# A change to a kernel

A Trainium2 kernel in Tile. Each change is traced through the code before it is run; then its result is given, and at the end why.

## The inputs

From the reference program:

~~~python
D_MODEL = 2048
BATCH = 1
SEQ = 256
DEPTH = 2
N_MIXERS = 2
N_S5 = (DEPTH + 1) // 2
N_CONV = DEPTH // 2
S5_GROUP = 16
S5_GROUPS = D_MODEL // S5_GROUP
S5_STATE = 64
S5_CHUNK = 128
DT_MIN = 1e-3
DT_MAX = 1e-1
CONV_WIDTH = 31
D_FF = ((8 * D_MODEL + 3 * 256 - 1) // (3 * 256)) * 256
ALPHA = (2 * DEPTH) ** 0.25
BETA = (8 * DEPTH) ** -0.25
LN_EPS = 1e-5
N_MOD = 6
kernel_name = 'hybrid_s5_conformer_conv_deepnorm_adaln'
_drawn_inputs = setup_inputs
def setup_inputs(seed: int = 0) -> dict:
    key = jax.random.key(seed)
    ks = jax.random.split(key, 24)
    f32 = jnp.float32
    D, G, P, I, F, W = D_MODEL, S5_GROUPS, S5_STATE, S5_GROUP, D_FF, CONV_WIDTH
    nrm = lambda k, shape, s: jax.random.normal(k, shape, f32) * s
    n_idx = jnp.arange(P, dtype=f32)
    return {
        'x': nrm(ks[0], (BATCH, SEQ, D), 1.0),
        'c': nrm(ks[1], (BATCH, D), 1.0),
        'ada_w': nrm(ks[2], (DEPTH, D, N_MOD * D), 0.1 * D ** -0.5),
        'ada_b': nrm(ks[3], (DEPTH, N_MOD * D), 0.01),
        'ln_g': 1.0 + nrm(ks[4], (DEPTH, 2, D), 0.01),
        'ln_b': nrm(ks[5], (DEPTH, 2, D), 0.01),
        's5_lam_re': -0.5 + nrm(ks[6], (N_S5, G, P), 0.01),
        's5_lam_im': math.pi * n_idx + nrm(ks[7], (N_S5, G, P), 0.01),
        's5_log_dt': jax.random.uniform(ks[8], (N_S5, G), f32, math.log(DT_MIN), math.log(DT_MAX)),
        's5_b_re': nrm(ks[9], (N_S5, G, P, I), (2 * I) ** -0.5),
        's5_b_im': nrm(ks[10], (N_S5, G, P, I), (2 * I) ** -0.5),
        's5_c_re': nrm(ks[11], (N_S5, G, I, P), (2 * P) ** -0.5),
        's5_c_im': nrm(ks[12], (N_S5, G, I, P), (2 * P) ** -0.5),
        's5_d': nrm(ks[13], (N_S5, D), 1.0),
        's5_w_glu': nrm(ks[14], (N_S5, D, 2 * D), BETA * D ** -0.5),
        'cv_w_pw1': nrm(ks[15], (N_CONV, D, 2 * D), D ** -0.5),
        'cv_w_dw': nrm(ks[16], (N_CONV, W, D), W ** -0.5),
        'cv_b_dw': nrm(ks[17], (N_CONV, D), 0.01),
        'cv_norm_g': 1.0 + nrm(ks[18], (N_CONV, D), 0.01),
        'cv_norm_b': nrm(ks[19], (N_CONV, D), 0.01),
        'cv_w_pw2': nrm(ks[20], (N_CONV, D, D), BETA * D ** -0.5),
        'ffn_w_gu': nrm(ks[21], (DEPTH, D, 2 * F), D ** -0.5),
        'ffn_w_down': nrm(ks[22], (DEPTH, F, D), BETA * F ** -0.5),
    }
def setup_inputs(seed=0):
    import zlib
    import numpy as np
    out = dict(_drawn_inputs(seed))
    spreads = {}
    factors = {'ada_b': 6.92,
     'ln_g': 2.769,
     'ln_b': 2.701,
     's5_lam_re': 64.0,
     's5_lam_im': 64.0,
     's5_log_dt': 64.0,
     's5_b_re': 64.0,
     's5_b_im': 64.0,
     's5_c_re': 64.0,
     's5_c_im': 64.0,
     'cv_b_dw': 8.0,
     'cv_norm_g': 64.0,
     'cv_norm_b': 64.0}
    for name, (base, spread) in spreads.items():
        noise = np.random.default_rng([zlib.crc32(name.encode()), seed]).standard_normal(out[name].shape)
        drawn = base * np.exp(spread * noise) if base else spread * noise
        out[name] = __import__('jax').numpy.asarray(drawn.astype(out[name].dtype))
    for name, factor in factors.items():
        out[name] = (out[name] * factor).astype(out[name].dtype)
    return out
~~~

## The kernel

This version passes the check below. Parts that the changes do not touch are left out, as marked.

~~~python
import math
from contextlib import ExitStack
import numpy as np
import concourse.bass as bass
import concourse.tile as tile
from concourse import mybir
from concourse.masks import make_identity
from concourse._compat import with_exitstack
F32 = mybir.dt.float32
F32R = mybir.dt.float32r
I32 = mybir.dt.int32
AF = mybir.ActivationFunctionType
ALU = mybir.AluOpType
ADD, SUB, MUL = ALU.add, ALU.subtract, ALU.mult
PSUM = bass.MemoryType.PSUM
P = 128
D = 2048
NCH = D // P
SEQ = 256
# ... lines 20 to 22 left out
CONV_G = 8
# ... lines 24 to 26 left out
EW = SEQ + 2
NS = 64
GI = 16
NPAIR = 64
# ... lines 31 to 34 left out
def _pi_pieces(bits, count):
    rest, pieces = math.pi / 2, []
    for _ in range(count):
# ... lines 38 to 40 left out
        pieces.append(p)
# ... lines 42 to 44 left out
class Ops:
    def __init__(self, nc, eng, pool, name="ops"):
        self.nc, self.e, self.pool, self.n, self.name = nc, eng, pool, 0, name
# ... lines 48 to 50 left out
        return self.pool.tile(list(shape), dtype, tag=self.name + tag if tag else name, name=name, bufs=bufs or 1)
    def ts(self, out, a, s1, op0, s2=None, op1=None):
        if op1 is None:
            self.e.tensor_scalar(out=out, in0=a, scalar1=s1, scalar2=None, op0=op0)
        else:
            self.e.tensor_scalar(out=out, in0=a, scalar1=s1, scalar2=s2, op0=op0, op1=op1)
# ... lines 57 to 63 stand in the diff
        u = self.tmp(k.shape, I32, tag="exp8")
        self.ts(u, t.bitcast(I32), 23, ALU.logical_shift_left)
        return u.bitcast(F32)
    def exp(self, out, x):
        sh = x.shape
# ... lines 69 to 71 left out
        self.ts(kf, kf, MAGIC, SUB)
        self.stt(r, kf, -0.693359375, xc, MUL, ADD)
        self.stt(r, kf, 2.12194440e-4, r, MUL, ADD)
        self.tt(z, r, r, MUL)
        self.ts(p, r, 1.9875691500e-4, MUL)
        for c in (1.3981999507e-3, 8.3334519073e-3, 4.1665795894e-2, 1.6666665459e-1):
            self.stt(p, p, c, r, ADD, MUL)
        self.stt(p, p, 5.0000001201e-1, z, ADD, MUL)
# ... lines 80 to 82 left out
        self.ts(k1, k1, MAGIC, SUB)
# ... lines 84 to 86 left out
    def sincos(self, s_out, c_out, x):
        sh = x.shape
        m, kf, r, z, sp, cp = (self.tmp(sh) for _ in range(6))
# ... lines 90 to 126 left out
class S5:
    def __init__(self, tc, const, ident, psum, psum_tag, psum2):
        self.psum2 = psum2
        self.tc, self.nc, self.ident = tc, tc.nc, ident
        self.psum, self.ptag = psum, psum_tag
        self.keep_ctx, self.work_ctx, self.mats_ctx = ExitStack(), ExitStack(), ExitStack()
        self.keep = self.keep_ctx.enter_context(tc.tile_pool(name="s5keep", bufs=1))
        self.cm = self.keep.tile([P, 4, NPAIR, GI], F32, name="cm")
        self.sel = self.keep.tile([P, 4, 2, 32], F32, name="sel")
        for q in range(4):
            p = 2 * (q % 2) + q // 2
            self.nc.vector.tensor_copy(out=self.sel[:, q], in_=bc(ident[:, 32 * p:32 * p + 32], 1, 2))
        self.fold = self.keep.tile([P, 32], F32, name="fold")
        for q in range(1, 4):
            self.nc.gpsimd.tensor_tensor(
                out=self.fold, in0=ident[:, 0:32] if q == 1 else self.fold, in1=ident[:, 32 * q:32 * q + 32], op=ADD)
        self.ap = const.tile([P, 2, NPAIR], F32, name="ap")
        self.qm, self.tq = {}, {}
        w = self.mats_ctx.enter_context(tc.tile_pool(name="s5mats", bufs=1, side="right"))
        self.mb = [w.tile([P, 2, 4, 2, 2, GI], F32, name=f"mb{i}") for i in range(2)]
        self.mc = [w.tile([P, 6, 4, 2, GI], F32, name=f"mc{i}") for i in range(2)]
        self.lz = [w.tile([P, 2, 2, P], F32, name=f"lz{i}") for i in range(2)]
        self.bd = [w.tile([P, P], F32, name=f"bd{i}") for i in range(2)]
        self.dd = [w.tile([P, P], F32, name=f"dd{i}") for i in range(2)]
        self.rh = [w.tile([P, 4, 2, HALF], F32, name=f"rho{i}") for i in range(2)]
        for i in range(2):
            for m in (self.mb, self.mc, self.bd, self.rh):
                self.nc.gpsimd.memset(m[i], 0.0)
# ... lines 155 to 201 left out
    def prep(self, pp):
# ... lines 203 to 219 left out
        wt = keep.tile([P, 8, 2, NPAIR], F32, name="wt")
        self.wt, self.half = wt[:, 1:], wt[:, 0]
# ... lines 222 to 252 left out
    def matrices(self, q, engines):
        nc, keep = self.nc, self.keep
        sl = slice(16 * q, 16 * q + 16)
        _, cfr, cfi, ar, ai = (bc(self.par[:, i, sl], 2, GI) for i in range(5))
# ... lines 257 to 284 left out
    def double(self, t, w, j, xt, yt, npair, v):
        n = 1 << j
        src = t[:, :, :, 0:n]
        if n == 1:
            src, xs, ys = t[:, :, :, 0], xt[:, :, :, 0], yt[:, :, :, 0]
            f = [bc(w[:, r, :], 1, 2) for r in range(2)]
        else:
            xs, ys = xt[:, :, :, 0:n], yt[:, :, :, 0:n]
# ... lines 293 to 296 left out
        for out, a, b, op in parts:
            last = v.tensor_tensor(out=out, in0=a, in1=b, op=op)
        return last
    def tables(self, ct, behind=()):
# ... lines 301 to 303 left out
        lo = 4 * (ct % 4)
        order = ExitStack()
# ... lines 306 to 313 left out
        order = ExitStack()
# ... lines 315 to 334 left out
        nc.scalar.copy(out=self.lz[ct % 2].rearrange("p h r b -> p (h r b)"), in_=bb)
# ... lines 336 to 349 left out
        for r_, end in ((0, False), (1, True)):
# ... lines 351 to 413 left out
):
    nc = tc.nc
    const = ctx.enter_context(tc.tile_pool(name="const", bufs=1))
    rawp = ctx.enter_context(tc.tile_pool(name="raw", bufs=4))
# ... lines 418 to 446 left out
    s5 = S5(tc, const, ident, auxp, "aux", pin_ctx.enter_context(tc.tile_pool(name="pin", bufs=2, space=PSUM)))
# ... lines 448 to 455 left out
    X = const.tile([P, NCH, SEQ], F32, name="X")
    c_rep = const.tile([P, NCH, 32], F32, name="c_rep")
    mod1 = const.tile([P, 6, NCH], F32, name="mod1")
    h_all = const.tile([P, 2 * NCH * EW], F32R, name="h")
    c_act = const.tile([P, NCH], F32, name="c_act")
    nc.scalar.activation(out=c_act, in_=c_col, func=AF.Sigmoid)
    nc.vector.tensor_tensor(out=c_act, in0=c_act, in1=c_col, op=MUL)
    nc.vector.tensor_copy(out=c_rep, in_=bc(c_act, 2, 32))
    mod = [const.tile([P, 6, NCH], F32, name="mod0"), mod1]
# ... lines 465 to 472 stand in the diff
            eng.dma_start(r[:, :kn, at:at + n], src[k0 * P:(k0 + kn) * P, c0:c0 + n].rearrange("(k p) n -> p k n", p=P))
            at += n
        return r
    class Later:
        def __init__(self):
            self.now, self.todo = 0, []
        def put(self, units, fn):
            self.todo.append((self.now + units, fn))
        def tick(self):
# ... lines 482 to 484 left out
            for _, fn in due:
# ... lines 486 to 489 left out
    later, turning = Later(), Later()
    def queue_behind(instructions):
        st = ExitStack()
        for i in instructions:
            st.enter_context(tc.issue_after(i.ins))
# ... lines 495 to 505 stand in the diff
            if kk == NCH - 1:
                part = tp.tile([P, 528], F32, tag="adas", name="adas", bufs=1)[:, :512][:, :n]
                nc.scalar.copy(out=part, in_=acc)
            yield
        nb, ch = n // P, c0 // P
        tr = aux("adat")
        for b in range(nb):
            nc.tensor.transpose(tr[:, b * P:(b + 1) * P], part[:, b * P:(b + 1) * P], ident)
        sums = tr[:, 1:1 + nb]
        with queue_behind([s5.ready]):
            nc.vector.tensor_reduce(
                out=sums, in_=tr[:, :n].rearrange("p (b q r) -> p b q r", q=4, r=32)[:, :, :, 0], axis=mybir.AxisListType.X, op=ADD)
        nc.vector.scalar_tensor_tensor(
            out=mod[layer][:, j, ch:ch + nb], in0=sums, scalar=plus_one(j), in1=ab_col[layer][:, 16 * j + ch:16 * j + ch + nb], op0=ADD, op1=ADD)
    class AdaQueue:
        def __init__(self, parts):
            self.todo = [(l, j, b, k) for l, j, b in parts for k in range(NCH if b == 0 else NCH // 2)]
            self.credit = 0.0
            self.rate = 0.0
            self.hold = False
            self.due, self.behind = [], False
        def run(self, marks=()):
# ... lines 528 to 541 left out
        def step(self):
            if not self.todo:
                return lambda: None
            layer, j, b0, k = self.todo.pop(0)
            nb = 4 - b0
            rows, n = 4 // nb, 512 * nb
            r = rawp.tile([P, 4, 512], F32, tag="raw", name="rawa").rearrange("p a b -> p (a b)").rearrange("p (k n) -> p k n", n=n)
# ... lines 549 to 551 left out
        def add(self, layer, j, b0, k, r):
            nb = 4 - b0
            rows, n = 4 // nb, 512 * nb
            if k == 0:
                self.acc = sp_ada.tile([P, D], F32, tag="adaacc", name="adaacc")
            acc = self.acc[:, :n]
            for i in range(rows):
                kk = rows * k + i
                if kk == 0:
                    nc.vector.tensor_scalar(out=acc, in0=r[:, 0], scalar1=c_act[:, 0:1], scalar2=None, op0=MUL)
                else:
                    nc.vector.scalar_tensor_tensor(out=acc, in0=r[:, i], scalar=c_act[:, kk:kk + 1], in1=acc, op0=MUL, op1=ADD)
            if kk < NCH - 1:
                return
            h = 32 * nb
            def total():
                ps = auxp.tile([P, 512], F32, tag="ada", name="adar", bufs=1)
                for b in range(nb):
                    nc.tensor.matmul(ps[32 * b:32 * b + 32, :], ones[:, 0:32], acc[:, 512 * b:512 * b + 512], start=True, stop=True)
                part = tp.tile([P, 528], F32, tag="adas", name="adas", bufs=1)[:, :512]
                nc.scalar.copy(out=part[:h], in_=ps[:h])
                later.put(1, lambda: turned(part))
            def turned(part):
                tr = aux("adat")
                for b in range(4):
                    nc.tensor.transpose(tr[:, b * h:(b + 1) * h], part[:h, b * P:(b + 1) * P], ident[:h, :h])
                nc.vector.scalar_tensor_tensor(
                    out=mod[layer][:, j, 4 * b0:].rearrange("p (b c) -> p c b", c=4),
                    in0=tr[:, :4 * h].rearrange("p (c b r) -> p c b r", b=nb, r=32)[:, :, :, 0],
                    scalar=plus_one(j), in1=ab_col[layer][:, 16 * j + 4 * b0:16 * j + 16].rearrange("p (b c) -> p c b", c=4),
                    op0=ADD, op1=ADD)
            later.put(1, total)
    def inverse_std(v, y, hv, t):
# ... lines 585 to 588 left out
        v.stt(y, t, 1.5849, y, SUB, MUL)
        c = 1.5 ** 0.2
        v.tt(t, y, y, MUL)
        v.tt(t, t, hv, MUL)
        v.stt(hv, t, 5.0 * c ** 2 / 3.0, t, SUB, MUL)
# ... lines 594 to 600 stand in the diff
            for k in range(2):
                nc.tensor.matmul(b[:, :SEQ], ones_m, z[:, k], start=k == 0, stop=k == 1)
            self.shift = self.sp.tile([P, SEQ], F32, tag="lnshift", name="shift", bufs=1)
            nc.scalar.copy(out=self.shift, in_=b[:, :SEQ])
            self.move(z)
        def move(self, z):
            nc.vector.tensor_tensor(out=z, in0=z, in1=bc(self.shift, 1, z.shape[1]), op=SUB)
        def add(self, i, z):
            sq = self.sp.tile([P, 2, SEQ], F32, tag="lnsq", name="lnsq", bufs=2)
            if i == 7 and self.halves:
                self.tail = z, sq
                self.marks = [nc.scalar.activation(out=sq[:, k], in_=z[:, k], func=AF.Square) for k in range(2)]
                return
            nc.scalar.activation(out=sq, in_=z, func=AF.Square)
            s = self.s
            if i == 0:
                self.first = (z, sq)
                return
            a, b = self.first or (s[:, 0], s[:, 1])
            self.first = None
            nc.vector.tensor_tensor(out=s[:, 0], in0=a, in1=z, op=ADD)
            if i == 6 and self.halves:
                self.behind = [lambda: nc.vector.tensor_tensor(out=s[:, 1], in0=b, in1=sq, op=ADD),
                               lambda: nc.vector.tensor_tensor(out=s[:, :, 0], in0=s[:, :, 0], in1=s[:, :, 1], op=ADD)]
            elif i < 7:
                nc.vector.tensor_tensor(out=s[:, 1], in0=b, in1=sq, op=ADD)
            else:
                self.tail = [(64, sq[:, 0]), (64, sq[:, 1])]
# ... lines 629 to 633 left out
        def finish(self, fill=None):
            sp, s = self.sp, self.s
            b = aux("lnsum")
            for k in range(2):
                for q in range(4):
                    t = slice(64 * q, 64 * q + 64)
                    nc.tensor.matmul(b[32 * q:32 * q + 32, 0:P], ones[:, 0:32], s[:, :, k, t], start=k == 0, stop=False)
            for n, (o, a) in enumerate(self.tail):
                for q in range(4):
                    t = slice(64 * q, 64 * q + 64)
                    mm = nc.tensor.matmul(b[32 * q:32 * q + 32, o:o + 64], ones[:, 0:32], a[:, t], start=False, stop=n == len(self.tail) - 1)
            if fill:
                with queue_behind([mm]):
                    next(fill)
            t, hv = (sp.tile([P, 64], F32, tag=n, name=n, bufs=1) for n in ("lnt", "lnhv"))
            yr = sp.tile([P, 2, 64], F32, tag="lny", name="lny", bufs=1)
            y = yr[:, 0]
            v = Ops(nc, nc.vector, sp)
# ... lines 652 to 658 stand in the diff
                mm = nc.tensor.matmul(rv[:, :, 64 * q:64 * q + 64], row_of[:, q, :], yr, start=True, stop=True)
            if fill:
                with queue_behind([mm]):
                    next(fill)
            return r
    def normal(z, r):
        n = z.shape[1]
# ... lines 666 to 690 stand in the diff
            if not feed:
                later.tick()
                ada.tick()
# ... lines 694 to 700 stand in the diff
                if u == 0:
                    with queue_behind(w.marks):
                        feed.start()
                    next(feed.fill, None)
                    feed(0)
                later.tick()
                if u + 1 < len(units):
                    feed(u + 1)
            turning.tick()
            last = u == len(units) - 1
            if u in before:
                before[u]()
            for part in [(b,) for b in range(len(acc))] if last and not in_turn else (tuple(range(len(acc))),):
                order = [(w.hi, k, h) for k in range(kn) for h in range(2)] + [(w.lo, k, 0) for k in range(kn)]
                if last and in_turn:
# ... lines 716 to 721 stand in the diff
                    for bank in part:
                        if wide:
                            nc.tensor.matmul(
                                acc[bank].rearrange("p a b -> p (a b)"), x[:, bank * HALF:(bank + 1) * HALF], wt[:, k], start=first, stop=end)
                            continue
                        for i, m in enumerate(banks[bank]):
# ... lines 728 to 734 stand in the diff
        for k in range(2):
            for t in range(2):
                o = k * SEQ + t * HALF
                nc.tensor.transpose(b[:, o:o + HALF], u[t][:, c0 + k * P:c0 + (k + 1) * P], ident)
        then(b.rearrange("p (k n) -> p k n", n=SEQ))
    def split(src, hi, lo):
        a = nc.scalar.copy(out=hi, in_=src)
        return a, nc.vector.tensor_tensor(out=lo, in0=src, in1=hi.bitcast(F32), op=SUB)
    class Feed:
        def __init__(self, stats, make, fill):
            self.stats, self.make, self.fill = stats, make, fill
            self.marks = []
# ... lines 747 to 756 stand in the diff
        hg, hb = const2.tile([P, NCH], F32, name=name + "g"), const2.tile([P, NCH], F32, name=name + "b")
        nc.vector.tensor_tensor(out=hg, in0=g, in1=sc1, op=MUL)
        nc.vector.tensor_tensor(out=hb, in0=b, in1=sc1, op=MUL)
        nc.vector.tensor_tensor(out=hb, in0=hb, in1=sh, op=ADD)
        return hg, hb
    def scaled(name, v, f):
        t = const2.tile([P, NCH], F32, name=name)
        nc.vector.tensor_scalar(out=t, in0=v, scalar1=f, scalar2=None, op0=MUL)
        return t
    def affine(out_, in_, g, b):
        return nc.scalar.activation(out=out_, in_=in_, func=AF.Identity, scale=g, bias=b)
    class Entry:
        def __init__(self, sp, stats, raw, hg, hb, xg, xb):
            self.sp, self.stats, self.hg, self.hb, self.xg, self.xb = sp, stats, hg, hb, xg, xb
            raw = raw.rearrange("p (k a n) -> p k a n", a=2, n=EW)
            self.hi, self.lo = raw[:, :, 0], raw[:, :, 1]
            for j, v in enumerate((hg, hb)):
                nc.scalar.copy(out=self.hi[:, :, SEQ + j], in_=v)
                nc.vector.tensor_tensor(out=self.lo[:, :, SEQ + j], in0=v, in1=self.hi[:, :, SEQ + j].bitcast(F32), op=SUB)
        def split(self, i):
            for ch in (2 * i, 2 * i + 1):
                g, hi = self.hg[:, ch:ch + 1], self.hi[:, ch, 0:SEQ]
# ... lines 779 to 787 left out
        def make(self, u):
            for i in (2 * u, 2 * u + 1):
                s2 = slice(2 * i, 2 * i + 2)
                h = self.sp.tile([P, 2, SEQ], F32, tag="hf", name="hf", bufs=2)
                for k in range(2):
                    ch = 2 * i + k
                    affine(h[:, k], X[:, ch], self.hg[:, ch:ch + 1], self.hb[:, ch:ch + 1])
                last = split(h, hh[:, s2], hl[:, s2])
                later.put(9 + i, lambda i=i: self.back(i))
            return last
        def panel(self, wsrc, segs, ahead, wp, then):
            sp = self.sp
            acc = [accp.tile([P, 2, SEQ], F32, tag="acc", name="acc").rearrange("p a b -> p (a b)") for _ in range(2)]
            acc += [aux("acc"), auxp.tile([P, 512], F32, tag="ada", name="acc", bufs=1)]
            w = ready.pop(0)
            last = []
            for u in range(4):
                coming = Unit(wp, wsrc, 4 * u + 4, 4, segs) if u < 3 else None
                order = [(wt, k, xx) for wt, xx in ((w.hi, self.hi), (w.lo, self.hi), (w.hi, self.lo)) for k in range(4)]
# ... lines 807 to 832 left out
            def final():
                nonlocal last
                with queue_behind(newest.marks):
                    held_back[:] = last = self.make(3)
            def constants():
                held_back.clear()
                cols = sp.tile([P, 4, 2], F32, tag="ecol", name="ecol", bufs=1)
                ts = [sp.tile([P, 2, SEQ], F32, tag="sg", name="sg", bufs=2) for _ in range(2)]
                with queue_behind([*last, *newest.marks]):
# ... lines 842 to 846 left out
                then([(ts[m // 2][:, m % 2], cols[:, m, 1:2], ts[m // 2]) for m in range(4)])
            later.put(4, final)
            turning.put(4, constants)
    def entry_gated(a, b, sp):
        s = sp.tile([P, SEQ], F32, tag="h0", name="h0", bufs=1)
# ... lines 852 to 858 stand in the diff
            if stats and stats.behind:
                with queue_behind([done]):
                    stats.behind.pop(0)()
        if stats is None:
            return
        i, z = ch // 2, X[:, ch:ch + 2]
        if i == 0:
            later.put(1, lambda: stats.begin(z))
            later.put(1, lambda: stats.add(0, z))
            for p in range(1, 8):
# ... lines 869 to 874 stand in the diff
        segs = [(off, 256), (width + off, 256)]
        if entry:
            def from_entry(vs):
                for i in range(2):
                    entry_gated(vs[i], vs[2 + i], sp)
                then(vs[0][2])
            entry.panel(wsrc, segs, [(256, 256), (width + 256, 256)], kw["wp"], from_entry)
            ada.credit = -3.0
            return
        acc = gemm(wsrc, 0, NCH, segs, xh, banks=((0, 2), (1, 3)), wide=wide, **kw)
        t = sp.tile([P, 2, SEQ], F32, tag="sg", name="sg", bufs=2)
        for i, ab in enumerate(acc):
            nc.scalar.activation(out=t[:, i], in_=ab[:, 1], func=AF.Sigmoid)
            nc.vector.tensor_tensor(out=t[:, i], in0=ab[:, 0], in1=t[:, i], op=MUL)
        if wide:
            turning.put(2, lambda: turned([t[:, 0], t[:, 1]], 0, then))
        else:
            then(t)
    def add_later(ys, gt, ch, stats, sp):
        yt = [sp.tile([P, 2, SEQ], F32, tag="sg", name="yt", bufs=2).rearrange("p a b -> p (a b)") for _ in range(2)]
        nc.scalar.copy(out=yt[0], in_=ys[0].rearrange("p a b -> p (a b)"))
# ... lines 896 to 898 left out
    def gu_cols(f):
        return [(f * P, 256), (DFF + f * P, 256)]
    class Output:
        def __init__(self, sp, g):
            self.sp, self.g = sp, g
            self.banks, self.xg = {}, {}
        def start(self):
            raw = rawp.tile([P, 4, 512], F32, tag="raw", name="lng").rearrange("p a b -> p (a b)")[0:3]
# ... lines 907 to 917 left out
        def rows_hi_hi_lo(self, raw):
            gb, lo = self.gr, ident[0:3, 2:3]
            hi = self.sp.tile([3, 1], F32, tag="lom", name="lom", bufs=1)
# ... lines 921 to 926 left out
        def scale(self, i, tag):
# ... lines 928 to 934 left out
                    b = auxp.tile([P, 512], F32, tag="ada", name="out", bufs=1)
# ... lines 936 to 938 left out
                    b = accp.tile([P, 2, SEQ], F32, tag="acc", name="out").rearrange("p a b -> p (a b)")
# ... lines 940 to 948 left out
        def finish(self, stats):
# ... lines 950 to 953 left out
            with tc.manual_schedule(engines={mybir.EngineType.PE}):
                b = accp.tile([P, 2, SEQ], F32, tag="acc", name="lnsum").rearrange("p a b -> p (a b)")
# ... lines 956 to 961 left out
                hi = sp.tile([P, 2], F32R, tag="lnmh", name="lnmh", bufs=1)
# ... lines 963 to 988 left out
            made = None
            for n in (0, 1, 2, 3, 4, 5, 6, 7):
                t, q, cols = place(n)
                bk, o, std = self.bank(t, q), self.o[:, n], y[:, t:t + 1]
                with queue_behind([made] if made else []):
# ... lines 994 to 996 left out
                    else:
                        made = nc.vector.scalar_tensor_tensor(out=o, in0=bk, scalar=std, in1=self.b[:, cols], op0=MUL, op1=ADD)
# ... lines 999 to 1001 left out
    def ffn(layer, gt, stats, wp, sp, fp, entry, ahead=None, output=None, follow=None):
        f0, out = 0, None
        for part, nf in enumerate((24, 20)):
# ... lines 1005 to 1028 left out
            for q in range(4):
# ... lines 1030 to 1037 left out
                    acc = [accp.tile([P, 2, SEQ], F32, tag="acc", name="acc") for _ in range(2)]
                    alone = {"acc": acc + [aux("acc").rearrange("p (a b) -> p a b", b=SEQ)], "banks": ((0, 1), (2,), (3,)), "apart": True}
                ys = gemm(ffn_w_down[layer], f0, nf, [(512 * q, 512)], chunks(f2), wp, ahead=ahead if last else None, wide=not last, **alone)
                if alone:
                    ys = [ys[0], (ys[1][:, 0], ys[2][:, 0])]
# ... lines 1043 to 1053 left out
    hh, hl = h2[:, :, 0], h2[:, :, 1]
    xh = chunks(h2)
# ... lines 1056 to 1066 left out
        for _ in range(n):
# ... lines 1068 to 1082 left out
    for i, _ in enumerate(s5.turn_mats()):
# ... lines 1084 to 1088 left out
    for j, s5.ready in enumerate(s5.quarter(0, nc.vector)):
# ... lines 1090 to 1107 left out
        return nc.scalar.copy(out=hmod[:, :, :, sk], in_=b[:, 0:4 * n].rearrange("p (h j k) -> p h j k", h=2, j=2))
# ... lines 1109 to 1125 left out
    def gelu(ct, u, y):
        vv, uu = y, u.rearrange("p (t c) -> p t c", t=2)
        def first(behind):
            nc.scalar.activation(out=uu, in_=vv, func=AF.Square, scale=math.sqrt(0.044715))
        def second(behind):
# ... lines 1131 to 1133 left out
        def third(behind):
            g = w.tile([P, SEQ], F32, tag="gl", name="gl", bufs=1)
            with queue_behind(behind):
                last = nc.vector.tensor_tensor(out=g.rearrange("p (t c) -> p t c", t=2), in0=uu, in1=vv, op=MUL)
# ... lines 1138 to 1148 left out
    tabs, held, coming = {}, None, None
# ... lines 1150 to 1152 left out
    def start_dense():
        nonlocal const2, wp
        const2 = ctx.enter_context(tc.tile_pool(name="const2", bufs=1, reuse_waits="tile"))
        wp = mctx.enter_context(tc.tile_pool(name="w", bufs=2, reuse_waits="tile"))
# ... lines 1157 to 1167 left out
    with tc.manual_schedule(engines={mybir.EngineType.PE}):
# ... lines 1169 to 1171 left out
        coming = 0, u, s5.drive(0, uh)
        with queue_behind([s5.last]):
            s5.factors()
        for _ in mats:
            pass
        ada_units(plan[0])
        for ct in range(NCH - 1):
# ... lines 1179 to 1194 left out
            coming = ct + 1, u, s5.drive(ct + 1, uh)
# ... lines 1196 to 1210 left out
    accp = None
    def last_scan():
# ... lines 1213 to 1216 left out
        accp = ctx.enter_context(tc.tile_pool(name="acc", bufs=4, space=PSUM))
# ... lines 1218 to 1224 left out
    ada = AdaQueue([(0, 3, 2), (0, 4, 0), (0, 5, 0)] + [(1, j, 0) for j in range(5)] + [(1, 5, 2)])
# ... lines 1226 to 1261 left out
    with mctx:
        sp = mctx.enter_context(tc.tile_pool(name="s", bufs=1, reuse_waits="tile"))
        sp_ada = mctx.enter_context(tc.tile_pool(name="ada", bufs=1, reuse_waits="tile"))
        stats = Stats("ln00", sp)
        def enter(name, stats, i, k, raw, pairs):
            layer, j = (i, 3) if k == 0 else (i + 1, 0)
# ... lines 1268 to 1276 left out
        bank = auxp.tile([P, 512], F32, tag="ada", name="acc", bufs=1)
        first = {"acc": [b.rearrange("p (a b) -> p a b", b=SEQ) for b in (aux("acc"), bank)], "before": {1: last_scan, 2: lambda: held_back.append(s5.end), 3: s5_end}}
        wide_raws = ExitStack()
        for i in range(8):
            if i == 1:
                raws[:] = [rawp] * 2 + [wide_raws.enter_context(tc.tile_pool(name="raw6", bufs=4, reuse_waits="tile"))] * 4
            if i == 7:
                raws[:] = [rawp]
                wide_raws.close()
                fp = f0ctx.enter_context(tc.tile_pool(name="f0", bufs=1, reuse_waits="tile"))
                raw = entry_raw(fp)
                entry = enter("f0", stats, 0, 0, raw, 7)
            with ExitStack() as order:
                if i == 0:
                    order.enter_context(tc.manual_schedule(engines={mybir.EngineType.PE}))
                gated(s5_w_glu[0], 256 * i, D, sp, lambda t, i=i: residual(t, mod[0][:, 2], 2 * i, stats), wp=wp, wide=i < 7,
                      ahead=(ffn_w_gu[0], gu_cols(0)) if i == 7 else None, **(first if i == 0 else {}))
# ... lines 1294 to 1299 left out
        ada.hold = False
        entry.split(7)
        stats = Stats("ln01", sp)
        ada.rate, ada.behind = 0.77, True
# ... lines 1304 to 1307 left out
        cp = cvctx.enter_context(tc.tile_pool(name="cv", bufs=1, reuse_waits="tile"))
        V = cp.tile([P, NCH, SEQ], F32, name="V")
        LP = WIDTH - 1 + SEQ + 1
        LS = 4 * CONV_G - 4 + SEQ
# ... lines 1312 to 1318 left out
        cstats = Stats("cln", sp)
        ada.rate = 0.25
# ... lines 1321 to 1328 left out
        def taps_matrix(c):
            lw = cp.tile([P, 4, CONV_G, 32], F32, tag="lw", name="lw", bufs=3)
# ... lines 1331 to 1334 left out
        def conv_in(i, t):
# ... lines 1336 to 1341 left out
            vs = [cp.tile([P, 4, LS], F32, tag="vs", name="vs", bufs=3) for _ in range(1 if mine else 2)]
# ... lines 1343 to 1348 left out
            else:
                later.put(wait - 3, to_scratch)
                later.put(wait - 2, lambda: conv_copies(scr[i], vs))
            for k, v in enumerate(vs):
                lw = taps_matrix(ch + k)
                later.put(wait + k, lambda k=k, v=v, lw=lw: conv_out(ch + k, v, lw))
# ... lines 1355 to 1358 left out
            for m in range(0, WIDTH, n):
                js = list(range(m, min(m + n, WIDTH)))
                later.put(begin + m // n, lambda js=js: conv_taps(ch + 1, acc, z[1], js, 0, js[-1] == WIDTH - 1))
        def half(k, ahead=None):
            c = 14 + k
            acc = gemm(cv_w_pw1[0], 0, NCH, [(P * c, P), (D + P * c, P)], xh, wp, banks=((1,), (0,)), wide=False, step=8, ahead=ahead)
            s = sp.tile([P, 2, SEQ], F32, tag="sg", name="sg", bufs=2)[:, 0]
            z = pad[1][:, k]
            nc.scalar.activation(out=s, in_=acc[0][:, 0], func=AF.Sigmoid)
            nc.vector.tensor_tensor(
                out=z[:, WIDTH - 1:LP - 1].rearrange("p (c t) -> p t c", t=2), in0=acc[1][:, 0].rearrange("p (t c) -> p t c", t=2),
                in1=s.rearrange("p (t c) -> p t c", t=2), op=MUL)
            v, lw = cp.tile([P, 4, LS], F32, tag="vs", name="vs", bufs=3), taps_matrix(c)
            if k == 0:
                nc.sync.dma_start(scr[7][:, :1], pad[1][:, :1])
                later.put(1, lambda: conv_copies(scr[7], [v]))
            return z, v, lw
        def conv_end(first, second):
            (_, v0, lw0), (z, v1, lw1) = first, second
# ... lines 1378 to 1383 stand in the diff
            conv_taps(15, sums, z, list(range(V_FROM, WIDTH)), V_FROM, True)
            o, a, shift = V[:, 14].rearrange("p (t c) -> p c t", t=2), acc0.rearrange("p (c t) -> p c t", t=2), cstats.shift.rearrange("p (t c) -> p c t", t=2)
# ... lines 1386 to 1393 stand in the diff
            for j in js:
                a = sums[(j - begin) % 2]
                if j == begin:
                    nc.vector.tensor_scalar(out=a, in0=z[:, j:j + SEQ], scalar1=w[:, j:j + 1], scalar2=cb_col[:, ch:ch + 1], op0=MUL, op1=ADD)
                elif j == begin + 1 and ch == 3:
                    nc.vector.tensor_scalar(out=a, in0=z[:, j:j + SEQ], scalar1=w[:, j:j + 1], scalar2=None, op0=MUL)
                elif j == begin + 1:
                    shift = cstats.shift.rearrange("p (t c) -> p c t", t=2)
                    nc.vector.scalar_tensor_tensor(out=pairs(a), in0=pairs(z[:, j:j + SEQ]), scalar=w[:, j:j + 1], in1=shift, op0=MUL, op1=SUB)
# ... lines 1403 to 1406 left out
            if ch == 15:
                nc.vector.tensor_tensor(out=acc, in0=acc, in1=V[:, ch], op=ADD)
                return
            y = sp.tile([P, SEQ], F32, tag="h0", name="conv", bufs=1)
            nc.vector.tensor_tensor(out=y, in0=acc, in1=V[:, ch], op=ADD)
            o = V[:, ch].rearrange("p (t c) -> p c t", t=2)
# ... lines 1413 to 1427 left out
                b = accp.tile([P, 2, SEQ], F32, tag="acc", name="spread").rearrange("p a b -> p (a b)")[:, :LS]
# ... lines 1429 to 1431 left out
        def conv_groups(acc, vs, lw, n, part=None):
            for g in part or range(n):
                for q in range(4):
                    nc.tensor.matmul(
                        acc[32 * q:32 * q + 32, :], lw[:, q, g, :], vs[:, q, 4 * g:4 * g + SEQ], start=g == 0, stop=g == n - 1)
        def conv_out(ch, vs, lw):
            acc = aux("conv")[:, :SEQ]
            conv_groups(acc, vs, lw, CONV_G)
            o, a = V[:, ch].rearrange("p (t c) -> p c t", t=2), acc.rearrange("p (c t) -> p c t", t=2)
            if ch < 2:
                nc.vector.tensor_scalar(out=o, in0=a, scalar1=cb_col[:, ch:ch + 1], scalar2=None, op0=ADD)
                if ch == 1:
                    later.put(1, lambda: cstats.begin(V[:, 0:2]))
                    later.put(1, lambda: cstats.add(0, V[:, 0:2]))
                return
            nc.vector.scalar_tensor_tensor(
                out=o, in0=a, scalar=cb_col[:, ch:ch + 1], in1=cstats.shift.rearrange("p (t c) -> p c t", t=2), op0=ADD, op1=SUB)
            there(ch)
        for i in range(7):
# ... lines 1451 to 1472 stand in the diff
            for k in range(2):
                ch = 2 * i + k
                gcol, bcol = cg_col[:, ch:ch + 1], cnb_col[:, ch:ch + 1]
                nc.scalar.activation(out=h[:, k], in_=V[:, ch], func=AF.Sigmoid, scale=gcol, bias=bcol)
                m1 = affine(V[:, ch], V[:, ch], gcol, bcol)
# ... lines 1478 to 1509 stand in the diff
                cvctx.close()
                fp = f1ctx.enter_context(tc.tile_pool(name="f1", bufs=1, reuse_waits="tile"))
        ada.hold = False
        stats = Stats("ln11", sp, halves=True)
        ada.rate = 0.5
        output = Output(sp, ln_gb(1, 1)[0])
        ffn(1, mod[1][:, 5], stats, wp, sp, fp, entry, output=output)
        output.finish(stats)
        f1ctx.close()
_INS = ["x", "c", "ada_w", "ada_b", "ln_g", "ln_b", "s5_lam_re", "s5_lam_im", "s5_log_dt", "s5_b_re", "s5_b_im",
        "s5_c_re", "s5_c_im", "s5_d", "s5_w_glu", "cv_w_pw1", "cv_w_dw", "cv_b_dw", "cv_norm_g", "cv_norm_b",
        "cv_w_pw2", "ffn_w_gu", "ffn_w_down"]
def kernel(**inputs):
# ... lines 1523 to 1526 left out
    for name in _INS:
        a = np.ascontiguousarray(inputs[name])
        arrays[f"in_{name}_dram"] = a
        args.append(nc.dram_tensor(f"in_{name}_dram", a.shape, mybir.dt.from_np(a.dtype), kind="ExternalInput").ap())
    args.append(nc.dram_tensor("out_0_dram", (1, SEQ, D), F32, kind="ExternalOutput").ap())
# ... lines 1532 to 1535 left out
~~~

## The check

Each version is built for the chip and then run in the instruction-level simulator with its race detector on. The run must end, and the outputs must be finite and agree with the reference within bounds. A version can fail by a data race, a semaphore race, a deadlock, NaN or inf, wrong values, a read of memory that it has not written, or a refusal by the build. The simulator fills memory that was never written with NaN and refuses most reads of bytes that still belong to an earlier tile. Tile gives a tile its slot at its first write; tiles of one tag take their slots in the order in which the code first writes them, while other ready work may be reordered; a deadlock over slots is found when the kernel is built. The race detector takes semaphore waits and drains, with what follows from them, as order. Queue order serves between TensorE's matmuls and transposes, except in the row-tile case below; on another engine it does not order a compute instruction's write after an earlier compute instruction's read, whatever the distance. It also counts as data races, when nothing orders them, two engines on one PSUM bank and 32-partition quadrant, reads included; two matmuls from different row tiles of one tiling mode into one bank and quadrant; and two Pool instructions in which different Q7 cores both read or both write the same 16 partitions, the cores being counted from each operand's start partition. A wait on an engine's compute instruction covers its earlier compute instructions. Most reads of SBUF or PSUM bytes last written under another tensor's name are refused, padding included.

## Change 1, to the kernel above

~~~diff
--- before.py
+++ after.py
@@ -57,7 +57,7 @@
     def tt(self, out, a, b, op):
         return self.e.tensor_tensor(out=out, in0=a, in1=b, op=op)
     def stt(self, out, a, s, b, op0, op1):
-        self.e.scalar_tensor_tensor(out=out, in0=a, scalar=s, in1=b, op0=op0, op1=op1)
+        return self.e.scalar_tensor_tensor(out=out, in0=a, scalar=s, in1=b, op0=op0, op1=op1)
     def pow2(self, k):
         t = self.tmp(k.shape, tag="exp7")
         self.ts(t, k, MAGIC + 127.0, ADD)
@@ -465,8 +465,9 @@
     raws = [rawp]
     def load_unit(src, k0, kn, segs, eng=nc.sync):
         r = raws[0].tile([P, 4, 512], F32, tag="raw", name="raw")
-        if kn > 4:
-            r = r.rearrange("p a b -> p (a b)").rearrange("p (k n) -> p k n", k=kn)
+        width = sum(n for _, n in segs)
+        if width != 512:
+            r = r.rearrange("p a b -> p (a b)").rearrange("p (k n) -> p k n", n=width)
         raws.append(raws.pop(0))
         at = 0
         for c0, n in segs:
@@ -495,11 +496,11 @@
         return st
     def plus_one(j):
         return 0.0 if j in (0, 3) else 1.0
-    def ada_block(layer, j, c0, n):
+    def ada_block(layer, j, c0, n, loads=()):
         acc = auxp.tile([P, 512], F32, tag="ada", name="ada", bufs=1)[:, :n]
         kn = 2048 // n
         for u in range(NCH // kn):
-            r = load_unit(ada_w[layer], kn * u, kn, [(j * D + c0, n)])
+            r = loads[u] if u < len(loads) else load_unit(ada_w[layer], kn * u, kn, [(j * D + c0, n)])
             for k in range(kn):
                 kk = kn * u + k
                 nc.tensor.matmul(acc[32 * (k % 4):32 * (k % 4) + 32, :], c_rep[:, kk, :], r[:, k, :], start=kk < 4, stop=kk >= NCH - 4)
@@ -594,7 +595,7 @@
         v.stt(y, hv, 1.25 * c ** 4, y, ADD, MUL)
     class Stats:
         def __init__(self, name, sp, halves=False):
-            self.sp, self.halves, self.behind = sp, halves, []
+            self.sp, self.halves, self.behind, self.then = sp, halves, [], None
             self.s = sp.tile([P, 2, 2, SEQ], F32, tag="lns", name=name + "_s", bufs=1)
         def begin(self, z):
             b = aux("shift")
@@ -652,7 +653,10 @@
             nc.scalar.activation(out=t, in_=b[:, 0:64], func=AF.Square, scale=math.sqrt(0.5) / D)
             v.stt(hv, b[:, 64:P], 0.5 / D, t, MUL, SUB)
             inverse_std(v, y, hv, t)
-            v.stt(yr[:, 1], b[:, 0:64], 1.0 / D, y, MUL, MUL)
+            end = v.stt(yr[:, 1], b[:, 0:64], 1.0 / D, y, MUL, MUL)
+            if self.then:
+                with queue_behind([end]):
+                    self.then()
             r = aux("lnrep")
             rv = r.rearrange("p (a t) -> p a t", t=SEQ)
             for q in range(4):
@@ -666,25 +670,36 @@
         nc.vector.tensor_tensor(out=z, in0=z, in1=bc(r[:, :SEQ], 1, n), op=MUL)
         return nc.vector.tensor_tensor(out=z, in0=z, in1=bc(r[:, SEQ:], 1, n), op=SUB)
     class Unit:
-        def __init__(self, wp, wsrc, k0, kn, segs, behind=()):
-            r = load_unit(wsrc, k0, kn, segs)
+        def __init__(self, wp, wsrc, k0, kn, segs, behind=(), raw=None):
+            r = load_unit(wsrc, k0, kn, segs) if raw is None else raw
             self.hi = wp.tile([P, 4, 512], F32R, tag="whi", name="whi")
             self.lo = wp.tile([P, 4, 512], F32R, tag="wlo", name="wlo")
+            width = sum(n for _, n in segs)
+            hi, lo = self.hi, self.lo
+            if width != 512:
+                self.hi, self.lo = (t.rearrange("p a b -> p (a b)").rearrange("p (k n) -> p k n", n=width) for t in (hi, lo))
+            if raw is not None:
+                self.raw = raw
+                return
+            if width != 512:
+                r = r.rearrange("p k n -> p (k n)").rearrange("p (a b) -> p a b", a=4)
             with queue_behind([*behind, *held_back]):
-                if kn > 4:
-                    r = r.rearrange("p k n -> p (k n)").rearrange("p (a b) -> p a b", a=4)
-                ks = slice(0, min(kn, 4))
-                m1 = nc.scalar.copy(out=self.hi[:, ks], in_=r[:, ks])
-                m2 = nc.vector.tensor_tensor(out=self.lo[:, ks], in0=r[:, ks], in1=self.hi[:, ks].bitcast(F32), op=SUB)
-            if kn > 4:
-                self.hi, self.lo = (t.rearrange("p a b -> p (a b)").rearrange("p (k n) -> p k n", k=kn) for t in (self.hi, self.lo))
+                ks = slice(0, kn * width // 512)
+                m1 = nc.scalar.copy(out=hi[:, ks], in_=r[:, ks])
+                m2 = nc.vector.tensor_tensor(out=lo[:, ks], in0=r[:, ks], in1=hi[:, ks].bitcast(F32), op=SUB)
             self.marks = [m1, m2]
             nonlocal newest
             newest = self
+        def split_hi(self):
+            for k, r in enumerate(self.raw):
+                nc.scalar.copy(out=self.hi[:, k], in_=r)
+        def split_lo(self, k):
+            m = nc.vector.tensor_tensor(out=self.lo[:, k], in0=self.raw[k], in1=self.hi[:, k].bitcast(F32), op=SUB)
+            self.marks = [m, m]
     ready, held_back, newest = [], [], None
     def gemm(wsrc, k0, kch, segs, x2, wp, feed=None, ahead=None, banks=((0, 1), (2, 3)), before={}, acc=None, wide=True, apart=False, step=4):
         in_turn = acc is not None and not apart
-        acc = acc or [accp.tile([P, 2, SEQ], F32, tag="acc", name="acc") for _ in range(2)]
+        acc = acc or [accp.tile([P, 2, SEQ], F32, tag="acc", name="acc") for _ in range(len(banks))]
         units = list(range(0, kch, step))
         for u, u0 in enumerate(units):
             kn = min(step, kch - u0)
@@ -694,7 +709,7 @@
             if ready:
                 w = ready.pop(0)
             else:
-                w = Unit(wp, wsrc, k0 + u0, kn, segs, feed.marks if feed and u == 1 else ())
+                w = Unit(wp, wsrc, k0 + u0, kn, segs, feed.marks if feed else ())
             if not feed:
                 ada.run(w.marks[1:] if ada.behind else ())
             if feed:
@@ -716,6 +731,8 @@
                     order.sort(key=lambda o: o[1])
                 if feed:
                     order = [(wt, k, h) for wt, h in ((w.hi, 0), (w.lo, 0), (w.hi, 1)) for k in range(kn)]
+                    if u == 0:
+                        order = [(wt, k, 0) for k in range(kn) for wt in (w.hi, w.lo)] + [(w.hi, k, 1) for k in range(kn)]
                 for n, (wt, k, h) in enumerate(order):
                     x = x2(u0 + k)[:, h]
                     first, end = u == 0 and n == 0, last and n == len(order) - 1
@@ -728,7 +745,7 @@
                             nc.tensor.matmul(
                                 acc[bank][:, i], wt[:, k, m * P:(m + 1) * P], x, start=first and i == 0, stop=end and i == len(banks[bank]) - 1)
         if ahead:
-            ready.append(Unit(wp, ahead[0], 0, 4, ahead[1]))
+            ready.append(Unit(wp, ahead[0], 0, 2048 // sum(n for _, n in ahead[1]), ahead[1]))
         return acc
     def turned(u, c0, then):
         b = aux("turned")
@@ -747,10 +764,7 @@
         def start(self):
             self.r = self.stats.finish(self.fill)
         def __call__(self, u):
-            for i in (2 * u, 2 * u + 1):
-                marks = self.make(i, self.r)
-                if i == 1:
-                    self.marks = marks
+            self.marks = self.make(u, self.r)
     def chunks(t):
         return lambda k: t[:, k]
     def fold(name, g, b, sc1, sh):
@@ -852,7 +866,7 @@
         nc.vector.tensor_scalar(out=b[0], in0=b[0], scalar1=b[1], scalar2=None, op0=SUB)
         nc.scalar.activation(out=s, in_=b[0], func=AF.Sigmoid)
         nc.vector.scalar_tensor_tensor(out=a[0], in0=a[0], scalar=a[1], in1=s, op0=SUB, op1=MUL)
-    def residual(y, gt, ch, stats=None):
+    def residual(y, gt, ch, stats=None, soon=False):
         for k in range(2):
             done = nc.vector.scalar_tensor_tensor(
                 out=X[:, ch + k], in0=y[k] if type(y) is tuple else y[:, k], scalar=gt[:, ch + k:ch + k + 1], in1=X[:, ch + k], op0=MUL, op1=ADD)
@@ -869,6 +883,8 @@
                 later.put(1 if p == 1 else 2 + p % 2, lambda p=p: stats.move(X[:, 2 * p:2 * p + 2]))
         elif i == 1 and later.todo:
             later.put(1, lambda: stats.add(1, z))
+        elif soon:
+            later.put(i, lambda: stats.add(i, z))
         else:
             stats.add(i, z)
     def gated(wsrc, off, width, sp, then, entry=None, wide=True, **kw):
@@ -1378,6 +1394,7 @@
             acc0, acc1 = (aux("conv")[:, :SEQ] for _ in range(2))
             conv_groups(acc0, v0, lw0, CONV_G, range(2))
             conv_spread(z, v1)
+            coming.split_hi()
             conv_groups(acc0, v0, lw0, CONV_G, range(2, CONV_G))
             conv_groups(acc1, v1, lw1, V_FROM // 4)
             sums = cp.tile([P, SEQ], F32, tag="vacc", name="vacc", bufs=2)
@@ -1386,8 +1403,9 @@
             nc.vector.scalar_tensor_tensor(out=o, in0=a, scalar=cb_col[:, 14:15], in1=shift, op0=ADD, op1=SUB)
             cstats.last(0, V[:, 14])
             o, a, b = V[:, 15].rearrange("p (t c) -> p c t", t=2), *(x.rearrange("p (c t) -> p c t", t=2) for x in (acc1, sums))
-            nc.vector.tensor_tensor(out=o, in0=a, in1=b, op=ADD)
+            made = nc.vector.tensor_tensor(out=o, in0=a, in1=b, op=ADD)
             cstats.last(1, V[:, 15])
+            return made
         def conv_taps(ch, acc, z, js, begin, last):
             w, sums = taps[ch], (acc, V[:, ch])
             pairs = lambda x: x.rearrange("p (c t) -> p c t", t=2)
@@ -1451,22 +1469,33 @@
             ada.hold = i > 5
             gated(cv_w_pw1[0], 256 * i, D, sp, lambda t, i=i: conv_in(i, t), entry if i == 0 else None, wp=wp)
         first = half(0)
-        second = half(1, (cv_w_pw2[0], [(0, 512)]))
+        second = half(1, (cv_w_pw2[0], [(0, 1024)]))
+        loads = [load_unit(ada_w[1], 4 * u, 4, [(5 * D, 512)]) for u in range(4)]
         later.flush()
+        spare = [cp.tile([P, 4, CONV_G, 32], F32, tag="lw", name="raw2", bufs=3).rearrange("p a b c -> p (a b c)"),
+                 cp.tile([P, 4, LS], F32, tag="vs", name="raw2", bufs=3).rearrange("p a b -> p (a b)")[:, :1024]]
+        for k, t in enumerate(spare):
+            nc.sync.dma_start(t, cv_w_pw2[0][(2 + k) * P:(3 + k) * P, 0:1024])
+        coming = Unit(wp, None, 2, 2, [(0, 1024)], raw=spare)
+        ready.append(coming)
         with tc.manual_schedule(engines={mybir.EngineType.PE}):
-            conv_end(first, second)
+            made = conv_end(first, second)
+        with queue_behind([made]):
+            coming.split_lo(0)
+        cstats.then = lambda: coming.split_lo(1)
         def swish(i, r):
             s2 = slice(2 * i, 2 * i + 2)
-            if i == 0:
+            if i < 2:
                 h = sp.tile([P, 2, SEQ], F32, tag="hf", name="hf", bufs=2)
-                for ch in range(2):
+                for k in range(2):
+                    ch = 2 * i + k
                     gcol, bcol = cg_col[:, ch:ch + 1], cnb_col[:, ch:ch + 1]
                     normal(V[:, ch:ch + 1], r)
-                    m1 = nc.scalar.activation(out=h[:, ch], in_=V[:, ch], func=AF.Sigmoid, scale=gcol, bias=bcol)
+                    m1 = nc.scalar.activation(out=h[:, k], in_=V[:, ch], func=AF.Sigmoid, scale=gcol, bias=bcol)
                     nc.vector.tensor_scalar(out=V[:, ch], in0=V[:, ch], scalar1=gcol, scalar2=bcol, op0=MUL, op1=ADD)
-                    nc.vector.tensor_tensor(out=h[:, ch], in0=h[:, ch], in1=V[:, ch], op=MUL)
-                    m2 = nc.vector.tensor_copy(out=hh[:, ch], in_=h[:, ch])
-                    nc.vector.tensor_tensor(out=hl[:, ch], in0=h[:, ch], in1=hh[:, ch].bitcast(F32), op=SUB)
+                    nc.vector.tensor_tensor(out=h[:, k], in0=h[:, k], in1=V[:, ch], op=MUL)
+                    m2 = nc.vector.tensor_copy(out=hh[:, ch], in_=h[:, k])
+                    nc.vector.tensor_tensor(out=hl[:, ch], in0=h[:, k], in1=hh[:, ch].bitcast(F32), op=SUB)
                 return m1, m2
             normal(V[:, s2], r)
             h = sp.tile([P, 2, SEQ], F32, tag="hf", name="hf", bufs=2)
@@ -1478,32 +1507,35 @@
             nc.vector.tensor_tensor(out=h, in0=h, in1=V[:, s2], op=MUL)
             return split(h, hh[:, s2], hl[:, s2])
         def fill():
-            blocks = [ada_block(1, 5, 0, 512), ada_block(1, 5, 512, 512)]
+            blocks = [ada_block(1, 5, 0, 512, loads), ada_block(1, 5, 512, 512)]
             units = [b for b in blocks for _ in range(4)]
             for n in (3, 2):
                 for _ in range(n):
                     next(units.pop(0))
                 yield
-            for i, b in enumerate(units + blocks):
-                later.put(1 + i, lambda b=b: next(b, None))
+            later.put(2, lambda: next(blocks[0], None))
+            for i, b in enumerate(units + blocks[1:]):
+                later.put(4 + i, lambda b=b: next(b, None))
         feed = Feed(cstats, swish, fill())
         ada.hold = False
         ada.finish(1, 2)
         stats = Stats("ln10", sp)
-        ada.rate = 0.6
+        ada.rate = 0.9
         f1ctx = ExitStack()
-        for q in range(4):
+        for q in (0, 2, 3):
             if q == 3:
                 ada.hold = True
                 raw = entry_raw(fp)
                 entry = enter("f1", stats, 1, 0, raw, 6)
-            wide = q in (1, 2)
-            ys = gemm(cv_w_pw2[0], 0, NCH, [(512 * q, 512)], xh, wp, feed if q == 0 else None,
-                      ahead=(ffn_w_gu[1], gu_cols(0)) if q == 3 else None, wide=wide)
+            wide = q == 2
+            kw = {"feed": feed, "banks": ((0, 1), (2, 3), (4, 5), (6, 7)), "step": 2} if q == 0 else {}
+            ys = gemm(cv_w_pw2[0], 0, NCH, [(512 * q, 512 if q else 1024)], xh, wp,
+                      ahead=(ffn_w_gu[1], gu_cols(0)) if q == 3 else None, wide=wide, **kw)
             if wide:
                 add_later(ys, mod[1][:, 2], 4 * q, stats, sp)
-            for i in range(0 if wide else 2):
-                residual(ys[i], mod[1][:, 2], 4 * q + 2 * i, stats)
+                continue
+            for i, y in enumerate(ys):
+                residual(y, mod[1][:, 2], 4 * q + 2 * i, stats, q == 0 and i > 1)
                 if q == 3:
                     entry.split(6 + i)
             if q == 0:
~~~

### Trace

1. Hunks, in order.
- `stt` returns its instruction.
- `load_unit` reshapes the `raw` tile by segment width instead of by `kn`.
- `ada_block` may take preloaded `loads`.
- `Stats` gains `then`, called in `finish` behind `end`.
- `Unit` handles width 1024, and a `raw` form with `split_hi`/`split_lo` (tags `whi`, `wlo`).
- `gemm` allocates `len(banks)` tiles of PSUM tag `acc`, uses `feed.marks` for every unit, orders the first fed unit differently, and sizes `ahead` by width.
- `Feed` makes one pair per unit.
- `residual` gains `soon`.
- `conv_end` calls `coming.split_hi()` and returns `made`.
- The tail adds four `loads` (tag `raw`), two `spare` tiles (tags `lw`, `vs`), `swish` for `i < 2`, a new `fill` timing, and a loop over q = 0, 2, 3 in which q = 0 is 1024 wide.

2. Shapes in `load_unit` and `Unit`. Width 512 with kn 4 leaves the tile as it is. `half` has width 256 and kn 8, giving [P,8,256], the old view. Width 1024 gives [P,2,1024]; `ahead` passes `2048 // 1024` = 2 chunks, rows 0 to 255. In `Unit`, `kn * width // 512` = 4 for each of these, so all of `hi` and `lo` is written. `nonlocal newest` stands after a `return`, but no use of the name precedes it in that function. All shapes agree.

3. Spare tiles. `lw` is 4·8·32 = 1024 floats. `LS` = 32 − 4 + 256 = 284, so `vs` holds 1136, sliced to 1024. Each DMA writes exactly the 1024 columns later read: rows 256–383 and 384–511, which are chunks 2 and 3, matching `Unit(wp, None, 2, 2, ...)`. No unwritten byte is read.

4. Slots of `vs` (bufs=3). Does the spare starve `v1`? `v0` is written by `conv_copies` (at latest in `later.flush()`), the spare by DMA after the flush, and `v1` by `conv_spread` after that. First-write order is v0, spare, v1: three live tiles for three slots. Those still to be vacated belong to earlier channels, whose `conv_out` matmuls were put into `later` and have been flushed. For `lw` the order is 14, 15, spare, again three. Neither spare's release is needed by `v1` or `lw1`, so no cycle closes here.

5. `whi`/`wlo` (bufs=2). `half(1)` uses two units; `ahead` takes the first one's slot and `coming` the second's. The latter waits only for `half(1)` matmuls, which precede `conv_end` on TensorE. The next new unit, u = 2, waits for u = 0's matmuls. `split_lo(0)` is the first write of `wlo` for `coming`; `split_lo(1)` follows from `self.then()`. At u = 1 both halves of `lo` and both of `hi` have writers earlier in the code, so Tile sees the dependencies.

6. Does `coming` exist at its uses? `conv_end` does not assign it, so it is the enclosing variable, set by `coming = Unit(...)` before the call. `made` and `end` are builder results usable with `.ins`. `split_lo` subtracts on VectorE with both inputs in SBUF from partition 0, so both start in one quadrant, the condition the Trainium skill gives for two SBUF inputs.

7. Slots of `raw` (four in `rawp`). `loads` takes four tiles, freed only by block 0's matmuls in `fill`. Could something between need `raw` first and block them? `ada.finish(1, 2)` comes between; if it still loaded data and ended in a `total`, its PSUM tag `ada` (bufs=1) would precede `ada_block`'s, and that would be a cycle. The queue must have done 8+16+16+48 = 88 steps for it to be idle. The second half's rate is 0.77 over ffn 0's units: 21 panels of 4 that tick the queue is 84, plus 4·6 + 3·5 = 39 with `ada.hold` off, so 123·0.77 less the 3 of `ada.credit = -3.0` ≈ 92 steps, besides steps in other phases. Thus (1,2) is finished well before and the call has nothing to load. The bodies of `finish` and `run` are left out; on the printed rates this closes.

8. `fill`. Two `next(fill)` calls run three and two trips: block 0's four, block 1's first. Block 1's `ada` PSUM tile follows block 0's copy into `part`. Then block 0's end is put at 2, block 1's three remaining trips at 4, 5, 6, its end at 7. `adas` has one buffer: block 0's transposes (tick 2) come before block 1's `part` (tick 6). q = 0 has eight ticks, so all seven fit.

9. PSUM for q = 0. `banks` has four pairs, m up to 7, and 7·128+128 = 1024 columns. Four `acc` tiles fill the four `accp` slots, one bank each; `spread` has released its own after its copy. `start=first and i == 0` clears one bank once per tile, and the second half overwrites with clear bits. The new u = 0 order keeps n = 0 as the start; hi·0, lo·0 and hi·1 for both chunks are all there. q = 2 then reuses slots after VectorE `residual` reads, which depend on nothing in q = 2.

10. `Feed` runs. u = 0 calls feed(0) and feed(1); a middle u = 3 calls feed(4); u = 6 calls feed(7); u = 7 none. Pair i covers chunks 2i, 2i+1, exactly unit i's `x2(u0 + k)`. The `lnrep` tile lives to u = 6; at most two `adat` tiles come meanwhile, while `lnsum` is already free. The aux buffer count is left out, but nothing issued ahead of feed(7) makes `lnrep`'s reads wait.

11. `residual` at q = 0 for i = 0..3. Puts: begin, add(0) and move(1) at 1, then add(1) at 1; move(2) at 2 and add(2) at 2; move(3) at 3 and add(3) at 3. Each move was put before its add, so adds see shifted data. Subtracting the shift after rather than before adding the branch gives the same sum up to rounding. q = 2's four ticks run all of these before its own `turned` residual for pairs 4 and 5, which falls into q = 3; the add order stays 0 to 7. `lnshift` and `lns` (bufs=1) were last read by `cstats` before these writes.

12. Column coverage: 0–1023, 1024–1535, 1536–2047, the whole of D. `ada.rate` 0.9 over 8 units is 7.2, as 0.6 over 12 was, so modulation parts for the entry keep pace. `cvctx.close()` still follows the last use of V and of the spares.

13. No fault was found. The riskiest new accesses are the borrowed `vs`/`lw` tiles and the four held `raw` slots; the first closes with `later.flush()` before the spare DMAs, the second with `loads[u]` consumed in `fill` before any further `raw` tile. The residual doubt lies in the unseen ada queue bodies, where a slot deadlock would show. A pass is expected.

Verdict before the run: it passes the check (chance of passing: 77 in 100).

### Result

The version passed the check.

## Why change 1 passed

A near version read memory that it had not written, or went out of bounds:

~~~text
RuntimeError: Attempt to read data for sbuf tensor whi_11938 (id: 1230) accessed memory that's potentially conflicting with
  - whi_11748 (line 675, id: 1223)
~~~

From that version to this one:

~~~diff
--- before.py
+++ after.py
@@ -685,5 +685,5 @@
                 r = r.rearrange("p k n -> p (k n)").rearrange("p (a b) -> p a b", a=4)
             with queue_behind([*behind, *held_back]):
-                ks = slice(0, min(kn, 4))
+                ks = slice(0, kn * width // 512)
                 m1 = nc.scalar.copy(out=hi[:, ks], in_=r[:, ks])
                 m2 = nc.vector.tensor_tensor(out=lo[:, ks], in0=r[:, ks], in1=hi[:, ks].bitcast(F32), op=SUB)
@@ -1395,4 +1395,5 @@
             conv_groups(acc0, v0, lw0, CONV_G, range(2))
             conv_spread(z, v1)
+            coming.split_hi()
             conv_groups(acc0, v0, lw0, CONV_G, range(2, CONV_G))
             conv_groups(acc1, v1, lw1, V_FROM // 4)
@@ -1478,9 +1479,9 @@
         coming = Unit(wp, None, 2, 2, [(0, 1024)], raw=spare)
         ready.append(coming)
-        coming.split_hi()
-        coming.split_lo(0)
-        coming.split_lo(1)
         with tc.manual_schedule(engines={mybir.EngineType.PE}):
             made = conv_end(first, second)
+        with queue_behind([made]):
+            coming.split_lo(0)
+        cstats.then = lambda: coming.split_lo(1)
         def swish(i, r):
             s2 = slice(2 * i, 2 * i + 2)
~~~

The near version broke at the 1024-wide `Unit`. `whi` and `wlo` are `[P, 4, 512]`, 2048 floats per partition. For `ahead` at width 1024, `2048 // 1024` gives `kn` = 2, and the fed units use `"step": 2`. The view `"p (k n) -> p k n", n=width` makes chunk 0 floats 0–1023 and chunk 1 floats 1024–2047. The matmuls `wt[:, k, m * P:(m + 1) * P]` read both.

`ks = slice(0, kn * width // 512)` gives 4 blocks, so both chunks are written.

The near version had `ks = slice(0, min(kn, 4))`, which is 2 blocks: 1024 floats, chunk 0 alone. Chunk 1 still held the earlier tile of the slot. The message fits that: a read of `whi_11938` meets memory of `whi_11748`. The reader is likely the matmul on chunk 1 of an ordinary 1024-wide unit, probably the `ahead` one; the message does not name it.

The rule, a refused read of bytes still belonging to an earlier tile, comes from the stated check and the message. In the kernel before the change every unit was 4×512 or 8×256, so `min(kn, 4)` was 4. On a chip the near version would likely multiply stale weights; not run.

The trace in hindsight. The forecast was right. Step 2 decided it: `kn * width // 512` is 4 for 4×512, 8×256 and 2×1024, so no chunk stays unwritten. Step 13 ranked the borrowed tiles and the held `raw` slots as riskiest; the near run failed instead at the write that step 2 had closed. Step 7 rested on left-out bodies of `ada.finish` and `run`, step 10 on an unprinted aux buffer count, and step 11's placing of the q = 2 residual on left-out lines of `add_later`. Step 12's equal pace counts the units of q = 3, for which the code sets `ada.hold = True`; what that flag stops is left out, so the equality is not shown. The pass settles the doubt about a slot deadlock for this build.

To carry over. When a tile's chunk width changes while a slice still counts fixed-size blocks, recompute how many elements the slice writes and compare them with every chunk that the matmuls read.
